# A change to a kernel

A Trainium2 kernel in Tile for eight cores. Each change is traced through the code before it is run; then its result is given, and at the end why.

## The inputs

From the reference program:

~~~python
D_MODEL = 1024
BATCH = 1
SEQ = 1024
DEPTH = 2
CTX_LEN = 256
GRID_W = 64
BLOCK = 128
WINDOW = 128
ROPE_BASE = 10000.0
EPS = 1e-6
NEG_INF = -1e30
H_A = 8
HKV_A = 2
G_A = H_A // HKV_A
HD_A = 64
SCALE_A = HD_A ** -0.5
H_B = 8
Q_LORA = 384
KV_LORA = 256
NOPE_B = 64
ROPE_B = 32
V_B = 64
SCALE_B = (NOPE_B + ROPE_B) ** -0.5
W_C = 512
CONV_K = 3
W_BRANCH = 512
IN_SIZES = (H_A * HD_A, HKV_A * HD_A, HKV_A * HD_A, W_BRANCH,
            Q_LORA, KV_LORA, ROPE_B, W_BRANCH,
            W_C, W_C, W_C, W_BRANCH,
            D_MODEL, D_MODEL, D_MODEL)
D_IN = sum(IN_SIZES)
kernel_name = "hybrid_gated_branch_diffusion_trunk"
_drawn_inputs = setup_float32
def setup_float32(seed: int = 0) -> dict:
    key = jax.random.key(0)
    ks = jax.random.split(key, 17)
    f32 = jnp.float32
    def nrm(k, shape, scale):
        return jax.random.normal(k, shape, f32) * scale
    return {
        "x": nrm(ks[0], (BATCH, SEQ, D_MODEL), 1.0),
        "c": nrm(ks[1], (BATCH, D_MODEL), 1.0),
        "ctx": nrm(ks[2], (BATCH, CTX_LEN, D_MODEL), 1.0),
        "c_ctx": nrm(ks[3], (D_MODEL,), 1.0),
        "w_mod": nrm(ks[4], (DEPTH, D_MODEL, 3 * D_MODEL), 0.5 * D_MODEL ** -0.5),
        "b_mod": nrm(ks[5], (DEPTH, 3 * D_MODEL), 0.01),
        "g_pre": 1.0 + nrm(ks[6], (DEPTH, D_MODEL), 0.05),
        "g_post": 1.0 + nrm(ks[7], (DEPTH, D_MODEL), 0.05),
        "w_in": nrm(ks[8], (DEPTH, D_MODEL, D_IN), D_MODEL ** -0.5),
        "sink": nrm(ks[9], (DEPTH, H_A), 1.0),
        "g_qa": 1.0 + nrm(ks[10], (DEPTH, Q_LORA), 0.05),
        "w_qb": nrm(ks[11], (DEPTH, Q_LORA, H_B * (NOPE_B + ROPE_B)), Q_LORA ** -0.5),
        "g_kva": 1.0 + nrm(ks[12], (DEPTH, KV_LORA), 0.05),
        "w_kvb": nrm(ks[13], (DEPTH, KV_LORA, H_B * (NOPE_B + V_B)), KV_LORA ** -0.5),
        "conv_w": nrm(ks[14], (DEPTH, CONV_K, W_C), CONV_K ** -0.5),
        "w_branch": nrm(ks[15], (DEPTH, 3, W_BRANCH, D_MODEL), W_BRANCH ** -0.5),
        "w_o": nrm(ks[16], (DEPTH, D_MODEL, D_MODEL), D_MODEL ** -0.5),
    }
def setup_float32(seed=0):
    import zlib
    import numpy as np
    out = dict(_drawn_inputs(seed))
    spreads = {}
    factors = {'b_mod': 3.01, 'g_post': 2.71, 'sink': 8.0, 'g_qa': 8.0, 'g_kva': 8.0}
    for name, (base, spread) in spreads.items():
        noise = np.random.default_rng([zlib.crc32(name.encode()), seed]).standard_normal(out[name].shape)
        drawn = base * np.exp(spread * noise) if base else spread * noise
        out[name] = jnp.asarray(drawn.astype(out[name].dtype))
    for name, factor in factors.items():
        out[name] = (out[name] * factor).astype(out[name].dtype)
    return out
def setup_inputs():
    return {k: jnp.asarray(v).astype(jnp.bfloat16) for k, v in setup_float32(0).items()}
~~~

## The kernel

This version passes the check below. Parts that the changes do not touch are left out, as marked.

~~~python
import numpy as np
import ml_dtypes
import concourse.bass as bass
from concourse import mybir
from concourse.kernels.custom_comms.mesh import tile_mesh_allgather_device, tile_mesh_alltoall_device
F16 = mybir.dt.float16
BF = mybir.dt.bfloat16
F32 = mybir.dt.float32
ALU = mybir.AluOpType
ACTF = mybir.ActivationFunctionType
AX = mybir.AxisListType.X
GROUPS = [list(range(8))]
EPS = 1e-6
TK = 160
# ... lines 15 to 27 left out
def _tables():
# ... lines 29 to 44 left out
    for r in range(8):
# ... lines 46 to 49 left out
        S = np.concatenate([np.tile(sb[:, t], (2, 1)), np.zeros((32, 32))], 1)
# ... lines 51 to 61 left out
    for hh in range(2):
# ... lines 63 to 77 left out
    E = np.concatenate([rot, rot2, rot, rot2], 0).T.copy()
    return tab, tq, msk.astype(ml_dtypes.bfloat16), perm.astype(np.float16), E
def kernel(tc, ins, outs):
    nc = tc.nc
    V, A, P, T = nc.vector, nc.scalar, nc.gpsimd, nc.tensor
# ... lines 83 to 101 left out
    with es:
        cp = es.enter_context(tc.tile_pool(name="const", bufs=1))
        wp = es.enter_context(tc.tile_pool(name="wring", bufs=NW))
        ap = es.enter_context(tc.tile_pool(name="act", bufs=1))
        sp = es.enter_context(tc.tile_pool(name="scr", bufs=2))
# ... lines 107 to 109 left out
        pY = es.enter_context(tc.tile_pool(name="pY", bufs=1, space=bass.MemoryType.PSUM))
# ... lines 111 to 114 left out
            return pS.tile([128, 512], F32, name="S", tag="S")
# ... lines 116 to 149 left out
        def after(inst, name):
# ... lines 151 to 153 left out
        def wload(l, c0, n=512, gate=None):
            win = ins["w_in"][l].rearrange("(k p) c -> p k c", p=128)
            t = wtile()
            for k in (0, 2, 4, 6):
                i = dma(t[:, k:k + 2, 0:n], win[:, k:k + 2, c0:c0 + n])
                if gate is not None and k == 0:
                    after(i, gate)
            return t
        def wload_lat(l, gate=None):
# ... lines 163 to 166 left out
            if gate is not None:
                after(i, gate)
# ... lines 169 to 211 left out
        perm = cp.tile([128, 128], F16, name="perm")
# ... lines 213 to 219 left out
        every = ap.tile([128, 10, FR], F16, name="every")
# ... lines 221 to 224 left out
        A.activation(th[:], cT, ACTF.Tanh, scale=0.5)
        sc = ap.tile([128, 16], F32, name="sc")
        V.scalar_tensor_tensor(sc[:], th[:], 1.0, cT, ALU.add, ALU.mult)
        V.tensor_scalar(sc[:], sc[:], 0.5, None, ALU.mult)
        sc4 = ap.tile([128, 4, 8], F16, name="sc4")
        V.tensor_copy(out=sc4[:, 0:2, :], in_=sc[:].rearrange("p (c k) -> p c k", c=2))
        V.tensor_tensor(sc4[:, 2:4, :], sc[:].rearrange("p (c k) -> p c k", c=2), sc4[:, 0:2, :], ALU.subtract)
# ... lines 232 to 234 left out
        def mod_part(l):
# ... lines 236 to 240 left out
            tile_mesh_allgather_device(tc, allmod[l][:], mymod[:, l, :], "R c (j p) -> S (R c j) p", sizes={"j": 3},
                                       replica_groups=GROUPS, stream="mod%d" % l)
        class Gather:
            def __init__(self, out, src, stream, **pat):
                self.out, self.src, self.pat = out, src, pat
                self.cm = tc.collective(replica_groups=GROUPS, shared_outs=[out], sems=1, stream=stream)
                self.cc = self.cm.__enter__()
            def send(self):
# ... lines 249 to 251 left out
                self.cm.__exit__(None, None, None)
# ... lines 253 to 265 left out
        V.tensor_copy(out=vec[:], in_=pt[:, 0:90])
        cw = cp.tile([128, 2, 3, 4], F32, name="cw")
        V.tensor_copy(out=cw[:].rearrange("p a b c -> p (a b c)"), in_=pt[:, 128:152])
# ... lines 269 to 277 left out
        def mod_cols(l):
            ps = mmt()
            T.matmul(ps[:, 0:48], lhsT=allmod[l][:], rhs=sel[:], start=True, stop=True)
            V.tensor_tensor(modc[:, l, :, :], ps[:, 0:48].rearrange("p (g c) -> p g c", c=2),
                            bmod[:, l, :].unsqueeze(2).broadcast_to([128, 24, 2]), ALU.add)
            V.scalar_tensor_tensor(av[:, l], modc[:, l, 8:16, :], 1.0,
                                   gpre[:, l, :].unsqueeze(2).broadcast_to([128, 8, 2]), ALU.add, ALU.mult)
            V.tensor_tensor(gg[:, l], modc[:, l, 16:24, :],
                            gpost[:, l, :].unsqueeze(2).broadcast_to([128, 8, 2]), ALU.mult)
        def warm(n):
            ps = mmt()
            for _ in range(n):
                T.matmul(ps[:], lhsT=o1024[:], rhs=o1024[:, 0:1].broadcast_to([128, 512]), start=True, stop=True)
        def rms_stats(sq, nk, ones, eps, n):
# ... lines 292 to 295 left out
            A.activation(rs[:, 0:n], st[:, 0:n], ACTF.Abs_reciprocal_sqrt, bias=epsb[float(eps)])
            return rs
        def h_stats(a, b):
            n = b - a
            sq = sp.tile([128, 8, n], BF, name="sq", tag="sq" if n <= 64 else "yB")
            for k in (0, 4):
                A.activation(sq[:, k:k + 4, 0:n], xT[:, k:k + 4, a:b], ACTF.Square)
# ... lines 303 to 310 left out
        def h_gen(l, h, a, b, rs):
            n = b - a
            g = 2 if n > 64 else 4
            for k0 in range(0, 8, g):
                u = sp.tile([128, g, TK if g == 2 else 64], F32, name="xh", tag="mb")
                V.tensor_tensor(u[:, :, 0:n], xT[:, k0:k0 + g, a:b], rs[:, 0:n].unsqueeze(1).broadcast_to([128, g, n]), ALU.mult)
                for i in range(g):
                    k = k0 + i
                    for c, aa, bb in parts(a, b):
                        o, x_ = h[:, k, aa:bb], u[:, i, aa - a:bb - a]
                        if c == 0 and k % 2 == 1:
                            A.activation(o, x_, ACTF.Identity, bias=modc[:, l, k, c:c + 1], scale=av[:, l, k, c:c + 1])
                        else:
                            V.tensor_scalar(o, x_, av[:, l, k, c:c + 1], modc[:, l, k, c:c + 1], ALU.mult, ALU.add)
# ... lines 325 to 340 left out
        def lat_norm(l, mine, st):
            psA, psB, n, nq, a, b, bq = st
            sqa = sp.tile([128, 3, TK], BF, name="sqa", tag="sql")
            A.activation(sqa[:, 0:2, 0:n], psA[:, 0:2 * n].rearrange("p (i t) -> p i t", i=2), ACTF.Square)
# ... lines 345 to 348 left out
            if nq > 0:
                sqb = sp.tile([128, 3, TK], BF, name="sqb", tag="sql")
                A.activation(sqb[:, :, 0:nq], psB[:, 0:3 * nq].rearrange("p (i t) -> p i t", i=3), ACTF.Square)
# ... lines 352 to 354 left out
            A.copy(mine[64:128, O_KR + a:O_KR + b], ps[64:128, 0:n])
# ... lines 356 to 361 left out
        def akv_x(l, W, h, mine):
# ... lines 363 to 368 left out
            kA = sp.tile([128, 128], F16, name="kA", tag="kA", bufs=1)
            A.copy(kA[:], ps[:, 0:128])
            A.copy(mine[:, O_VA:O_VA + 128], ps[:, 128:256])
# ... lines 372 to 376 left out
        def akv_c(l, W, h, mine):
# ... lines 378 to 383 left out
            A.copy(mine[:, O_KA + 128:O_KA + 160], ps[:, 0:32])
            A.copy(mine[:, O_VAC:O_VAC + 32], ps[:, 32:64])
            mh = mine[:, O_H:O_H + 32].rearrange("p (k c) -> p k c", c=4)
            P.tensor_copy(out=mh[:, :, 2:4], in_=h[:, :, 128:160:31])
        def akv_rot(kA, t2, mine):
# ... lines 389 to 392 left out
            return V.tensor_tensor(mine[:, O_KA:O_KA + 128], t1[:], t2[:], ALU.add).ins.name
# ... lines 394 to 404 left out
        h = ap.tile([128, 8, TK], F16, name="h", tag="h")
        mine = ap.tile([128, FR], F16, name="mine", tag="mine")
# ... lines 407 to 413 left out
        lat_cc = Gather(every[:, 1:9, :], mine[:], "lat", repeat="R p f -> S p R f")
# ... lines 415 to 422 left out
        id16 = cp.tile([128, 128], F16, name="id16")
        dma(id16[:], id16_d[:, :])
# ... lines 425 to 428 left out
        nsink = cp.tile([128, 16], F32, name="nsink")
# ... lines 430 to 438 left out
        def layer(l, W, h, mine, Wn):
            last = l == 1
            N = 128 if last else TK
            pe = N / 1950.0
            rx = every[:, 1:9, :]
            if l == 0:
                V.tensor_scalar(nsink[:], sinkb[:], -1.0, None, ALU.mult)
# ... lines 446 to 462 left out
            def silu_units(wt, o):
                def evac(i0, g, pv):
                    t = sp.tile([128, 4, TK], F16, name="tz", tag="tz")
                    A.activation(t[:, 0:g, 0:N], pv, ACTF.Tanh, scale=0.5)
                    V.scalar_tensor_tensor(o[:, i0:i0 + g, 0:N], t[:, 0:g, 0:N], 1.0, pv, ALU.add, ALU.mult)
                return proj_units([(wt, i * 128) for i in range(4)], N, h, evac, G)
            def gate_units(wts, o):
                def evac(i0, g, pv):
                    A.activation(o[:, i0:i0 + g, 0:N], pv, ACTF.Tanh, scale=0.5)
                return proj_units([(wts[i // 4], (i % 4) * 128) for i in range(8)], N, h, evac, G)
            def at(shape, name, dt=F16, tag=None):
                return ap.tile(shape, dt, name=name, tag=tag or name)
            qA = at([128, 4, TK], "qA")
            qAr = at([128, 4, 128], "qAr")
            def qa_evac(i0, g, pv):
                A.activation(qA[:, i0:i0 + g, 0:N], pv, ACTF.Copy, scale=0.125)
            units.extend(proj_units([(W["qa"], i * 128) for i in range(4)], N, h, qa_evac, G))
            def qa_rot():
# ... lines 481 to 484 left out
                V.tensor_tensor(t2[:], qA[:, :, 0:128], tab[:, 0:128].unsqueeze(1).broadcast_to([128, 4, 128]), ALU.mult)
                V.tensor_tensor(t1[:], ps[:].rearrange("p (j t) -> p j t", j=4),
                                tab[:, 128:256].unsqueeze(1).broadcast_to([128, 4, 128]), ALU.mult)
                V.tensor_tensor(qAr[:], t1[:], t2[:], ALU.add)
            szA, szB, szC = at([128, 4, TK], "szA"), at([128, 4, TK], "szB"), at([128, 4, TK], "szC")
# ... lines 490 to 493 left out
            units.extend(silu_units(W["za"], szA))
            units.extend(silu_units(W["zc"], szC))
            bz = szC
            def bz_evac(i0, g, pv):
                V.tensor_tensor(bz[:, i0:i0 + g, 0:N], pv, szC[:, i0:i0 + g, 0:N], ALU.mult)
# ... lines 499 to 505 left out
            tga, tgb, tgc = at([128, 8, TK], "tga"), at([128, 8, TK], "tgb"), at([128, 8, TK], "tgc")
            units.extend(gate_units(W["ga"], tga))
            latc = at([128, 2, 8, 32], "latc")
            kx = at([128, 8, 128], "kx")
            kc = at([128, 8, 32], "kc")
            P.tensor_copy(out=kc[64:128], in_=rx[64:128, :, O_KR + 128:O_KR + 160])
            P.tensor_copy(out=latc[:], in_=rx[:, :, O_LK:O_LK + 2 * TK].rearrange("p r (k t) -> p k r t", k=2)[:, :, :, 128:160])
            A.copy(kx[64:128], rx[64:128, :, O_KR:O_KR + 128])
# ... lines 514 to 516 left out
            qx = at([128, 8, 128], "qx")
            qc = at([128, 8, 32], "qc")
            def kproj(r0, rn):
# ... lines 520 to 523 left out
                pv = ps[0:64, 0:rn * TK].rearrange("p (r t) -> p r t", r=rn)
                A.copy(kx[0:64, r0:r0 + rn, :], pv[:, :, 0:128])
                V.tensor_copy(out=kc[0:64, r0:r0 + rn, :], in_=pv[:, :, 128:160])
            def qproj(r0, rn):
# ... lines 528 to 531 left out
                pv = ps[:, 0:rn * N].rearrange("p (r t) -> p r t", r=rn)
                V.tensor_tensor(qx[:, r0:r0 + rn, :], pv[:, :, 0:128], tq[:, r0:r0 + rn, 0:128], ALU.mult)
                if not last:
                    V.tensor_tensor(qc[:, r0:r0 + rn, :], pv[:, :, 128:160], tq[:, r0:r0 + rn, 128:160], ALU.mult)
            def vproj(v):
# ... lines 537 to 541 left out
                A.copy(v[:, 0:8, :], ps[:].rearrange("p (t d) -> p t d", t=8))
# ... lines 543 to 561 left out
            vB = at([128, 10, 64], "vB")
# ... lines 563 to 567 left out
            hC = at([128, 8, 164], "hC")
# ... lines 569 to 576 left out
            kd = at([128, 2, 640], "kd")
            vwin = at([128, 3, 128], "vwin")
            vcT = at([128, 8, 32], "vcT")
# ... lines 580 to 589 left out
            NC = 130 if last else 164
            zz = at([128, 4, 164], "zz")
            ccs = at([128, 4, 164], "ccs")
            def cc_evac(i0, g, pv):
                A.copy(ccs[:, i0:i0 + g, 0:NC], pv)
            def uc_evac(i0, g, pv):
                V.tensor_tensor(zz[:, i0:i0 + g, 0:NC], pv, ccs[:, i0:i0 + g, 0:NC], ALU.mult)
            units.extend(proj_units([(W["cc"], i * 128) for i in range(4)], NC, hC, cc_evac, 2))
            units.extend(proj_units([(W["uc"], i * 128) for i in range(4)], NC, hC, uc_evac, 2))
            yzA, yzB, yzC = at([128, 4, TK], "yzA"), at([128, 4, TK], "yzB"), at([128, 4, TK], "yzC")
            def conv(i):
                def f():
                    cv = sp.tile([128, 164], F32, name="cv", tag="cv")
                    c1 = cv[:, 1:NC - 1]
                    V.tensor_scalar(c1, zz[:, i, 0:NC - 2], cw[:, l, 0, i:i + 1], None, ALU.mult)
                    for t in (1, 2):
                        V.scalar_tensor_tensor(c1, zz[:, i, t:NC - 2 + t], cw[:, l, t, i:i + 1], c1, ALU.mult, ALU.add)
# ... lines 607 to 622 left out
            def merge_units(bi, yz, tg, first, n):
# ... lines 624 to 626 left out
                for dt in range(8):
                    def f(dt=dt):
# ... lines 629 to 635 left out
                        if o == per - 1:
                            c0 = dt - o
                            pv = ps[:, 0:per * n].rearrange("p (i t) -> p i t", i=per)
                            ma = get_macc()[:, c0:c0 + per, 0:n]
                            if first:
                                V.scalar_tensor_tensor(ma, tg[:, c0:c0 + per, 0:n], 1.0, pv, ALU.add, ALU.mult)
                            else:
                                tmp = sp.tile([128, 4, 128], F32, name="mb", tag="mb")
                                tv = tmp[:].rearrange("p a b -> p (a b)")[:, 0:per * n].rearrange("p (i t) -> p i t", i=per)
                                V.scalar_tensor_tensor(tv, tg[:, c0:c0 + per, 0:n], 1.0, pv, ALU.add, ALU.mult)
                                P.tensor_tensor(ma, ma, tv, ALU.add)
# ... lines 647 to 651 left out
            units.append((0.0, lambda: mbox.update(done=True)))
            slow = []
            if not last:
                mn = ap.tile([128, FR], F16, name="mine", tag="mine")
                state["mn"] = mn
                cx = {}
                def bc(v):
                    return v.unsqueeze(2).broadcast_to([128, 8, 32])
# ... lines 660 to 662 left out
                def c_init():
# ... lines 664 to 667 left out
                    yo = sp.tile([128, 4, 32], F16, name="yo", tag="yo", bufs=1)
# ... lines 669 to 671 left out
                def c_merge(bi, yz, tg):
                    def f():
# ... lines 674 to 679 left out
                        V.scalar_tensor_tensor(t, tg[:, :, 128:160], 1.0, ps[:, 0:256].rearrange("p (i t) -> p i t", i=8),
                                               ALU.add, ALU.mult)
                        if bi == 1:
                            P.tensor_tensor(get_macc()[:, :, 128:160], get_macc()[:, :, 128:160], t, ALU.add)
                        else:
                            cx["m"] = sp.tile([128, 8, 32], F16, name="m16c", tag="m16c", bufs=1)
                            V.tensor_tensor(cx["m"][:], get_macc()[:, :, 128:160], t, ALU.add)
                    return f
                def c_out(half):
                    def f():
                        if half == 0:
                            cx["ps"] = mmt()
                        ps = cx["ps"]
                        for i in range(half * 4, half * 4 + 4):
                            for k in range(8):
                                T.matmul(ps[:, i * 32:(i + 1) * 32], lhsT=W["o"][half][:, k, (i % 4) * 128:(i % 4 + 1) * 128],
                                         rhs=cx["m"][:, k, :], start=(k == 0), stop=(k == 7))
                        if half == 1:
                            pv = ps[:, 0:256].rearrange("p (i t) -> p i t", i=8)
                            cx["sq"] = sp.tile([128, 8, 32], BF, name="sqc", tag="sqc")
                            A.activation(cx["sq"][:], pv, ACTF.Square)
                            cx["og"] = c_tmp()
                            V.tensor_tensor(cx["og"], pv, bc(gg[:, 0, :, 1]), ALU.mult)
# ... lines 703 to 708 left out
                def c_rs(ones, nk, eps):
                    rs = sp.tile([128, 32], F32, name="rsc", tag="rsc")
                    A.activation(rs[:], c_stat(ones, nk), ACTF.Abs_reciprocal_sqrt, bias=epsb[float(eps)])
                    return rs
                def c_res():
                    rs = c_rs(o1024, 8, 16 * EPS)
                    P.tensor_tensor(cx["og"], cx["og"], rs[:].unsqueeze(1).broadcast_to([128, 8, 32]), ALU.mult)
                    P.tensor_tensor(xT[:, :, 128:160], xT[:, :, 128:160], cx["og"], ALU.add)
                    cx["sq"] = sp.tile([128, 8, 32], BF, name="sqc", tag="sqc")
                    P.tensor_tensor(cx["sq"][:], xT[:, :, 128:160], xT[:, :, 128:160], ALU.mult)
                def c_h():
                    rs = c_rs(o1024, 8, EPS)
                    t = c_tmp()
                    P.tensor_tensor(t, xT[:, :, 128:160], rs[:].unsqueeze(1).broadcast_to([128, 8, 32]), ALU.mult)
                    P.tensor_tensor(t, t, bc(av[:, 1, :, 1]), ALU.mult)
                    cx["h"] = sp.tile([128, 8, 32], F16, name="hnc", tag="m16c", bufs=1)
                    P.tensor_tensor(cx["h"][:], t, bc(modc[:, 1, 0:8, 1]), ALU.add)
                def c_lat():
                    hh, wkv = cx["h"], Wn["kv"]
                    ps = mmt()
                    for k in range(8):
                        for i in range(2):
                            T.matmul(ps[:, i * 32:(i + 1) * 32], lhsT=wkv[:, k, i * 128:(i + 1) * 128], rhs=hh[:, k, :],
                                     start=(k == 0 and i == 0), stop=(k == 7), skip_group_check=True)
                        T.matmul(ps[:, 128:160], lhsT=Wn["kr"][:, k, :], rhs=hh[:, k, :], start=False, stop=(k == 7),
                                 skip_group_check=True)
                        T.matmul(ps[:, 64:96], lhsT=wkv[:, k, 256:384], rhs=hh[:, k, :], start=False, stop=(k == 7),
                                 skip_group_check=True)
                        T.matmul(ps[:, 96:128], lhsT=wkv[:, k, 384:512], rhs=hh[:, k, :], start=False, stop=(k == 7),
# ... lines 738 to 740 left out
                    A.copy(lc32[:, 0:5, :], ps[:, 0:160].rearrange("p (i t) -> p i t", i=5))
                    cx["sq"] = sp.tile([128, 8, 32], BF, name="sqc", tag="sqc")
                    P.tensor_tensor(cx["sq"][:, 0:2, :], lc32[:, 0:2, :], lc32[:, 0:2, :], ALU.mult)
                    cx["R"] = sp.tile([64, TK], F32, name="R", tag="R")
                    P.tensor_copy(out=cx["R"][0:32, 0:32], in_=lc32[0:32, 4, :])
                    P.memset(cx["R"][32:64, 0:32], 0.0)
                    P.tensor_copy(out=mn[:, O_KA + 128:O_KA + 160], in_=lc32[:, 2, :])
                    P.tensor_copy(out=mn[:, O_VAC:O_VAC + 32], in_=lc32[:, 3, :])
                def c_norm():
                    lc32 = cx["l"]
                    ps = mmt()
                    T.matmul(ps[:, 0:32], lhsT=Er[:], rhs=cx["R"][:, 0:32], start=True, stop=True)
                    A.copy(mn[64:128, O_KR + 128:O_KR + 160], ps[64:128, 0:32])
                    rs = c_rs(o256, 2, EPS)
                    for i in range(2):
                        P.tensor_scalar(lc32[:, i, :], lc32[:, i, :], gkva[:, 2 + i:3 + i], None, ALU.mult)
                        P.tensor_tensor(mn[:, O_LK + i * TK + 128:O_LK + i * TK + 160], lc32[:, i, :], rs[:], ALU.mult)
                slow = [c_init, c_merge(1, yzB, tgb), c_merge(0, yzA, tga), c_out(0), c_out(1)]
            nqt = 8 if last else 10
            lpB, nmB = at([128, 10, 3], "lpB", F32), at([128, 10, 3], "nmB", F32)
            lpA, nmA = at([128, 8, 3], "lpA", F32), at([128, 8, 3], "nmA", F32)
            V.memset(lpA[:], 1.0)
            V.tensor_copy(out=nmA[:, :, 2], in_=nsink[:, 8 * l:8 * l + 8])
            acc = {}
            ysend = at([64, 8, 128], "ysend")
            yR = at([64, 8, 128], "yR")
# ... lines 767 to 784 stand in the diff
                E.tensor_tensor(yv, yv, g[:, 0:n, 0:C].unsqueeze(3).broadcast_to([128, n, C, 64]), ALU.mult)
                if C == 3:
                    E.tensor_tensor(yv[:, :, 0, :], yv[:, :, 0, :], yv[:, :, 1, :], ALU.add)
                E.tensor_tensor(out, yv[:, :, 0, :], yv[:, :, C - 1, :], ALU.add)
            def b_job(t):
                C = 3 if t < 8 else 1
                grp, box = t // 4, {}
                def mk(c):
                    def f():
                        S = smt()
                        if t >= 8:
                            T.matmul(S[:, 0:256], lhsT=qcf[:, (t - 8) * 128:(t - 7) * 128], rhs=kcf, start=True, stop=True)
                            return S[:, 0:256]
                        q = qxf[:, t * 128:(t + 1) * 128]
                        if c < 2:
                            T.matmul(S[:], lhsT=q, rhs=kxf[:, c * 512:(c + 1) * 512], start=True, stop=True)
                            return S[:]
                        T.matmul(S[:, 0:256], lhsT=q, rhs=kcf, start=True, stop=True)
                        return S[:, 0:256]
                    def pv(prT):
                        if c == 0:
                            box["y"] = pY.tile([128, 192], F32, name="y", tag="Y")
                        y = box["y"]
                        k0, n = (4 * c, 4 if c < 2 else 2) if t < 8 else (8, 2)
                        for j in range(n):
                            T.matmul(y[:, c * 64:(c + 1) * 64], lhsT=prT[:, j * 128:(j + 1) * 128], rhs=vB[:, k0 + j, :],
                                     start=(j == 0), stop=(j == n - 1))
                        if c == C - 1:
# ... lines 813 to 819 stand in the diff
                n = 4 if grp < 2 else 2
                ts = slice(grp * 4, grp * 4 + n)
                y = acc["B", grp]
                y16 = sp.tile([128, 4, 64], F16, name="y16", tag="y16")
                acc["y16", grp] = y16
                if grp == 2:
                    rl = sp.tile([128, 2], F32, name="rl", tag="rl")
# ... lines 827 to 833 stand in the diff
                y16 = acc["y16", grp]
                pt = pT.tile([64, 4, 128], F16, name="pt", tag="T")
                for i in range(n):
                    T.transpose(pt[:, i, :], y16[:, i, :], id16[:])
                if grp == 2:
                    V.tensor_copy(out=ysc[:], in_=pt[:, 0:2, :].rearrange("p c (r t) -> p (c r) t", r=4))
                    yc_cc.send()
                    return
                V.tensor_copy(out=ysend[:, grp * 4:grp * 4 + 4, :], in_=pt[:])
                if grp == 1:
                    state["y"].send()
                    if not last:
                        state["cc"] = Gather(every[:, 1:9, :], mn[:], "lat", repeat="R p f -> S p R f")
            def open_y():
                while not last and "mod1" not in state:
                    c, f = units.pop(0)
                    f()
                state["y"] = Gather(yR[:], ysend[:], "y", rearrange="R p S t -> S p R t")
            def vctx_make():
                pt = pT.tile([128, 2, 128], F16, name="pt", tag="T")
                for kt in range(2):
                    T.transpose(pt[:, kt, :], vcT[:, kt * 4:(kt + 1) * 4, :].rearrange("p r t -> p (r t)"), id16[:])
                V.tensor_copy(out=vctx[:], in_=pt[:])
            def a_job(hh):
                kv, j, b, box = hh // 4, hh // 2, (hh % 2) * 64, {}
                def c0():
                    S = smt()
                    T.matmul(S[:, 0:384], lhsT=qAr[b:b + 64, j, :], rhs=kd[b:b + 64, kv, 0:384], start=True,
                             stop=False, skip_group_check=True)
                    T.matmul(S[:, 0:128], lhsT=id16[:], rhs=msk[:, 0:128], start=False, stop=False, skip_group_check=True)
                    T.matmul(S[:, 256:384], lhsT=id16[:], rhs=msk[:, 128:256], start=False, stop=True, skip_group_check=True)
                    return S[:, 0:384]
                def c1():
                    S = smt()
                    T.matmul(S[:, 0:256], lhsT=qAr[b:b + 64, j, :], rhs=kd[b:b + 64, kv, 384:640], start=True, stop=True)
                    return S[:, 0:256]
                def mk(c):
                    def pv(prT):
                        if c == 0:
                            box["y"] = pY.tile([128, 192], F32, name="y", tag="Y")
                        y = box["y"]
                        src, n = (vwin, 3) if c == 0 else (vctx, 2)
                        for k in range(n):
                            T.matmul(y[:, c * 64:(c + 1) * 64], lhsT=prT[:, k * 128:(k + 1) * 128],
                                     rhs=src[:, k, kv * 64:(kv + 1) * 64], start=(k == 0), stop=(k == n - 1))
                        if c == 1:
                            grp = hh // 4
# ... lines 881 to 891 stand in the diff
            def a_put(h0, n):
                y16 = acc["yA16", h0]
                pt = pT.tile([128, 512], F16, name="pt", tag="T")
                for i in range(n // 2):
                    T.transpose(pt[:, i * 128:(i + 1) * 128], y16[:, 2 * i:2 * i + 2, :].rearrange("p a d -> p (a d)"), id16[:])
# ... lines 897 to 904 stand in the diff
                        hh = half * 4 + i
                        b = (hh % 2) * 64
                        T.matmul(S[i * 32:(i + 1) * 32, 0:256], lhsT=qA[b:b + 64, hh // 2, 128:160],
                                 rhs=kd[b:b + 64, half, 384:640], start=True, stop=True, tile_position=(b, i * 32))
                    return S[:, 0:256]
                def pv(prT):
                    y = pY.tile([128, 192], F32, name="y", tag="Y")[:, 0:64]
                    for i in range(4):
                        for kt in range(2):
# ... lines 914 to 939 stand in the diff
                V.tensor_copy(out=yRo[64:128], in_=yR[:, 1::2, :])
# ... lines 941 to 953 stand in the diff
                b_job(5) + [lambda: b_send(0), lambda: a_mul(0, 4, P)] + a_job(4) + b_job(6) + [lambda: a_put(0, 4)] + b_job(7) + \
                a_job(5) + [lambda: b_mul(1, V)] + a_job(6)[0:1]
            tail6 = a_job(6)
            seq = []
            plan = plan[:-1] + tail6[0:1] + [lambda: b_send(1)] + tail6[1:] + [lambda: a_mul(4, 2, V)] + a_job(7)
            for c in plan:
                if isinstance(c, dict):
                    seq.append(c)
                else:
                    seq[-1]["after"].append(c)
            seq[-2]["after"].append(yzb_make)
            wsum = [sum(c["n"] for c in seq) - (4 if last else 14)]
            def fill_pt(w):
                if "done" not in mbox:
                    fill((sum(c for c, _ in units) - debt[0]) * w / max(wsum[0], w))
                else:
                    warm(1)
# ... lines 971 to 985 stand in the diff
                    n = c0["n"]
                    pt = pT.tile([128, 512], F16, name="pt", tag="T")
                    for k in range(n):
                        T.transpose(pt[:, k * 128:(k + 1) * 128], c0["pr"][:, k * 128:(k + 1) * 128], id16[:])
                    c0["prT"] = sp.tile([128, 512], F16, name="prT", tag="prT", bufs=3)
                    V.tensor_copy(out=c0["prT"][:, 0:n * 128], in_=pt[:, 0:n * 128])
                    fill_pt(n / 2)
                if cm is not None:
                    cm["pv"](cm["prT"])
                    for f in cm["after"]:
                        f()
                    if c0 is not None:
                        fill_pt(n / 2)
                if slow and "done" in mbox:
                    slow.pop(0)()
            a_mul(6, 2, V)
            a_put(4, 2)
            fill_all()
            a_put(6, 2)
            while slow:
                slow.pop(0)()
            A.activation(junk0[:], ept[:, 0:1], ACTF.Abs_reciprocal_sqrt)
            m16 = at([128, 8, 128], "m16", tag="ysend")
            def merge(a, b):
                n = b - a
                for c0 in (0, 4):
                    ps = mmt()
                    for i in range(4):
                        for k in range(4):
                            T.matmul(ps[:, i * n:(i + 1) * n], lhsT=W["br"][0][:, k, (c0 + i) * 128:(c0 + i + 1) * 128],
                                     rhs=yzA[:, k, a:b], start=(k == 0), stop=(k == 3))
                    pv = ps[:, 0:4 * n].rearrange("p (i t) -> p i t", i=4)
                    tmp = sp.tile([128, 4, 128], F32, name="mb", tag="mb")
                    tv = tmp[:, :, 0:n]
                    V.scalar_tensor_tensor(tv, tga[:, c0:c0 + 4, a:b], 1.0, pv, ALU.add, ALU.mult)
                    V.tensor_tensor(m16[:, c0:c0 + 4, a:b], get_macc()[:, c0:c0 + 4, a:b], tv, ALU.add)
            if last:
                merge(0, 128)
                fin = sp.tile([128, 1024], BF, name="fin", tag="yB")
                ss = sp.tile([128, 2], F32, name="ss", tag="ss")
                po = []
                for c in range(2):
# ... lines 1028 to 1031 left out
                    A.activation(j_[:], ps[:], ACTF.Square, accum_out=ss[:, c:c + 1])
                    po.append(ps)
                s1 = sp.tile([128, 1], F32, name="s1", tag="s1")
                V.tensor_tensor(s1[:], ss[:, 0:1], ss[:, 1:2], ALU.add)
                rf = sp.tile([128, 1], F32, name="rf", tag="rf")
                A.activation(rf[:], s1[:], ACTF.Abs_reciprocal_sqrt, bias=epsb[float(16 * EPS)], scale=1.0 / 1024)
                for c in range(2):
                    sl = slice(c * 512, (c + 1) * 512)
                    t = sp.tile([128, 512], F32, name="tf", tag="u", bufs=1)
                    V.scalar_tensor_tensor(t[:], po[c][:], rf[:], ggrow[:, sl], ALU.mult, ALU.mult)
                    V.tensor_tensor(fin[:, sl], t[:], xtok[:, sl], ALU.add)
                return fin
            hn = ap.tile([128, 8, TK], F16, name="h", tag="h")
            mn, lat_cc = state["mn"], state["cc"]
            def out_mm(a, b):
# ... lines 1047 to 1051 left out
                for c0 in (0, 4):
                    ps = smt()
                    for i in range(4):
                        for k in range(8):
                            T.matmul(ps[:, i * n:(i + 1) * n], lhsT=W["o"][c0 // 4][:, k, i * 128:(i + 1) * 128],
                                     rhs=m16[:, k, a:b], start=(k == 0), stop=(k == 7))
                    A.activation(sq[:, c0:c0 + 4, 0:n], ps[:, 0:4 * n].rearrange("p (i t) -> p i t", i=4), ACTF.Square)
                    for i in range(4):
                        def f(i=i, c0=c0, ps=ps):
                            A.activation(og[c0 // 4][:, i, 0:n], ps[:, i * n:(i + 1) * n], ACTF.Copy,
                                         scale=gg[:, l, c0 + i, (a >= 128) * 1:(a >= 128) * 1 + 1])
                        if c0 == 0:
# ... lines 1064 to 1069 left out
            def out_res(a, b, og, rs):
                n = b - a
                for c0 in (0, 4):
                    o = og[c0 // 4][:, :, 0:n]
                    V.tensor_tensor(o, o, rs[:, 0:n].unsqueeze(1).broadcast_to([128, 4, n]), ALU.mult)
                    V.tensor_tensor(xT[:, c0:c0 + 4, a:b], xT[:, c0:c0 + 4, a:b], o, ALU.add)
# ... lines 1076 to 1107 left out
            def xtok_unit(k0):
                def f():
# ... lines 1110 to 1112 left out
                    A.copy(xtok[:, k0 * 128:(k0 + 4) * 128], ps[:])
                return f
            def ggt_unit():
# ... lines 1116 to 1118 left out
                A.copy(ggT[:], ps[0:8, 0:128])
                P.tensor_tensor(ggrow[0:8, :].rearrange("p (k t) -> p k t", k=8), ggT[:].unsqueeze(1).broadcast_to([8, 8, 128]),
                                id32[0:8, 0:8].unsqueeze(2).broadcast_to([8, 8, 128]), ALU.mult)
            def ggrow_unit():
# ... lines 1123 to 1127 left out
                for c in range(2):
                    A.copy(ggrow[:, c * 512:(c + 1) * 512], pss[c][:])
# ... lines 1130 to 1135 left out
        tile_mesh_allgather_device(tc, allo, fin[:], "R p f -> S p R f", replica_groups=GROUPS)
        nc.sync.dma_start(out=outs[0][0].rearrange("(r p) d -> p r d", p=128), in_=allo)
~~~

## The check

Each version is built for the chip and then run in the instruction-level simulator with its race detector on. The run must end, and the outputs must be finite and agree with the reference within bounds. A version can fail by a data race, a semaphore race, a deadlock, NaN or inf, wrong values, a read of memory that it has not written, or a refusal by the build. The simulator fills memory that was never written with NaN and refuses most reads of bytes that still belong to an earlier tile. Tile gives a tile its slot at its first write; tiles of one tag take their slots in the order in which the code first writes them, while other ready work may be reordered; a deadlock over slots is found when the kernel is built.

## Change 1, to the kernel above

~~~diff
--- before.py
+++ after.py
@@ -767,18 +767,28 @@
             ysc, yRc = at([64, 8, 32], "ysc"), at([64, 8, 32], "yRc")
             vctx = at([128, 2, 128], "vctx")
             yc_cc = None if last else Gather(yRc[:], ysc[:], "yc", rearrange="R p S t -> S p R t")
-            def weights(nm3, l3, n, tag):
-                nf = sp.tile([128, 4], F32, name="nf", tag="nf" + tag)
-                V.tensor_reduce(nf[:, 0:n], nm3, axis=AX, op=ALU.min)
+            def weights(E, nm3, l3, n, tag):
+                nf = sp.tile([128, 4], F32, name="nf", tag="nf" + tag)[:, 0:n]
                 g = sp.tile([128, 4, 3], F32, name="g", tag="g" + tag)
                 gv = g[:, 0:n, :]
-                V.tensor_tensor(gv, nf[:, 0:n].unsqueeze(2).broadcast_to([128, n, 3]), nm3, ALU.subtract)
+                lf = sp.tile([128, 4, 3], F32, name="lf", tag="lf" + tag)[:, 0:n, :]
+                def bc3(v):
+                    return v.unsqueeze(2).broadcast_to([128, n, 3])
+                if E is V:
+                    V.tensor_reduce(nf, nm3, axis=AX, op=ALU.min)
+                else:
+                    P.tensor_tensor(nf, nm3[:, :, 0], nm3[:, :, 1], ALU.min)
+                    P.tensor_tensor(nf, nf, nm3[:, :, 2], ALU.min)
+                E.tensor_tensor(gv, bc3(nf), nm3, ALU.subtract)
                 A.activation(gv, gv, ACTF.Exp)
-                lf = sp.tile([128, 4, 3], F32, name="lf", tag="lf" + tag)
-                V.tensor_tensor(lf[:, 0:n, :], l3, gv, ALU.mult)
-                V.tensor_reduce(nf[:, 0:n], lf[:, 0:n, :], axis=AX, op=ALU.add)
-                V.reciprocal(nf[:, 0:n], nf[:, 0:n])
-                V.tensor_tensor(gv, gv, nf[:, 0:n].unsqueeze(2).broadcast_to([128, n, 3]), ALU.mult)
+                E.tensor_tensor(lf, l3, gv, ALU.mult)
+                if E is V:
+                    V.tensor_reduce(nf, lf, axis=AX, op=ALU.add)
+                else:
+                    P.tensor_tensor(nf, lf[:, :, 0], lf[:, :, 1], ALU.add)
+                    P.tensor_tensor(nf, nf, lf[:, :, 2], ALU.add)
+                V.reciprocal(nf, nf)
+                E.tensor_tensor(gv, gv, bc3(nf), ALU.mult)
                 return g
             def combine(E, out, y, g, n, C):
                 yv = y[:, 0:n, 0:64 * C].rearrange("p t (c d) -> p t c d", c=C)
@@ -813,7 +823,7 @@
                             if ("B", grp) not in acc:
                                 acc["B", grp] = sp.tile([128, 4, 192], F32, name="yB", tag="yB")
                             A.copy(acc["B", grp][:, t % 4, 0:64 * C], y[:, 0:64 * C])
-                    return dict(S=f, nm=nmB[:, t, c:c + 1], third=None, lp=lpB[:, t, c:c + 1],
+                    return dict(S=f, nm=nmB[:, t, c:c + 1], lp=lpB[:, t, c:c + 1],
                                 n=4 if (t < 8 and c < 2) else 2, pv=pv, after=[])
                 return [mk(c) for c in range(C)]
             def b_mul(grp, E):
@@ -827,7 +837,7 @@
                     V.reciprocal(rl[:], lpB[:, 8:10, 0])
                     V.tensor_tensor(y16[:, 0:2, :], y[:, 0:2, 0:64], rl[:].unsqueeze(2).broadcast_to([128, 2, 64]), ALU.mult)
                 else:
-                    g = weights(nmB[:, ts, :], lpB[:, ts, :], n, "B")
+                    g = weights(E, nmB[:, ts, :], lpB[:, ts, :], n, "B")
                     combine(E, y16[:, 0:n, :], y, g, n, 3)
             def b_send(grp):
                 n = 4 if grp < 2 else 2
@@ -881,11 +891,11 @@
                             if ("A", grp) not in acc:
                                 acc["A", grp] = sp.tile([128, 4, 128], F32, name="yA", tag="yA")
                             A.copy(acc["A", grp][:, hh % 4, :], y[:, 0:128])
-                    return dict(S=(c0, c1)[c], nm=nmA[:, hh, c:c + 1], third=None, lp=lpA[:, hh, c:c + 1], n=3 - c, pv=pv, after=[])
+                    return dict(S=(c0, c1)[c], nm=nmA[:, hh, c:c + 1], lp=lpA[:, hh, c:c + 1], n=3 - c, pv=pv, after=[])
                 return [mk(0), mk(1)]
             def a_mul(h0, n, E):
                 hs = slice(h0, h0 + n)
-                g = weights(nmA[:, hs, :], lpA[:, hs, :], n, "A")
+                g = weights(E, nmA[:, hs, :], lpA[:, hs, :], n, "A")
                 y16 = sp.tile([128, 4, 64], F16, name="yA16", tag="yA16")
                 acc["yA16", h0] = y16
                 combine(E, y16[:, 0:n, :], acc["A", h0 // 4][:, h0 % 4:h0 % 4 + n, :], g, n, 2)
@@ -897,8 +907,6 @@
                 V.tensor_tensor(yzA[:, h0 // 2:(h0 + n) // 2, 0:128], pt[:, 0:64 * n].rearrange("p (i t) -> p i t", i=n // 2),
                                 szA[:, h0 // 2:(h0 + n) // 2, 0:128], ALU.mult)
             def ac_job(half):
-                lc = sp.tile([128, 1], F32, name="lc", tag="lc")
-                nm = sp.tile([128, 1], F32, name="nmx", tag="nmx")
                 def c0():
                     S = smt()
                     for i in range(4):
@@ -914,26 +922,24 @@
                             T.matmul(y[i * 32:(i + 1) * 32, :], lhsT=prT[:, kt * 128 + i * 32:kt * 128 + (i + 1) * 32],
                                      rhs=vctx[:, kt, half * 64:half * 64 + 64], start=(kt == 0), stop=(kt == 1),
                                      tile_position=(0, i * 32))
-                    e1 = sp.tile([128, 1], F32, name="e1", tag="e1")
-                    V.tensor_tensor(e1[:], nm[:], skc[:, half:half + 1], ALU.subtract)
-                    A.activation(e1[:], e1[:], ACTF.Exp)
-                    V.tensor_tensor(lc[:], lc[:], e1[:], ALU.add)
-                    r = sp.tile([128, 1], F32, name="rc", tag="rc")
-                    V.reciprocal(r[:], lc[:])
-                    yc16 = sp.tile([128, 64], F16, name="yc16", tag="yc16")
-                    V.tensor_scalar(yc16[:], y, r[:], None, ALU.mult)
-                    def done():
-                        pz = pY.tile([128, 192], F32, name="y", tag="Y")[:, 0:64]
-                        for i in range(4):
-                            b = (i % 2) * 64
-                            T.matmul(pz[b:b + 64, (i // 2) * 32:(i // 2) * 32 + 32], lhsT=yc16[:], rhs=id16[:, i * 32:(i + 1) * 32],
-                                     start=True, stop=True, tile_position=(0, b))
-                        V.tensor_tensor(yzA[:, half * 2:half * 2 + 2, 128:160], pz.rearrange("p (i t) -> p i t", i=2),
-                                        szA[:, half * 2:half * 2 + 2, 128:160], ALU.mult)
-                    acc["done", half] = done
-                return [dict(S=c0, third=skc[:, half:half + 1], nm=nm[:], lp=lc[:], n=2, pv=pv, after=[])]
-            def ac_done(half):
-                return lambda: acc["done", half]()
+                    if half == 0:
+                        acc["yC"] = sp.tile([128, 2, 64], F32, name="yC", tag="sqc")
+                    A.copy(acc["yC"][:, half, :], y)
+                return [dict(S=c0, nm=nmC[:, half, 0:1], lp=lpC[:, half, 0:1], n=2, pv=pv, after=[])]
+            def ac_mul():
+                g = weights(P, nmC[:], lpC[:], 2, "A")
+                y16 = sp.tile([128, 4, 64], F16, name="yA16", tag="yA16")
+                acc["yC16"] = y16
+                P.tensor_tensor(y16[:, 0:2, :], acc["yC"][:], g[:, 0:2, 0:1].broadcast_to([128, 2, 64]), ALU.mult)
+            def ac_put():
+                pz = pY.tile([128, 192], F32, name="y", tag="Y")
+                for half in range(2):
+                    for i in range(4):
+                        b = (i % 2) * 64
+                        T.matmul(pz[b:b + 64, half * 64 + (i // 2) * 32:half * 64 + (i // 2) * 32 + 32],
+                                 lhsT=acc["yC16"][:, half, :], rhs=id16[:, i * 32:(i + 1) * 32],
+                                 start=True, stop=True, tile_position=(0, b))
+                V.tensor_tensor(yzA[:, :, 128:160], pz[:, 0:128].rearrange("p (i t) -> p i t", i=4), szA[:, :, 128:160], ALU.mult)
             def yzb_make():
                 yRo = at([128, 4, 128], "yRo", tag="ccs")
                 V.tensor_tensor(yzB[0:64, :, 0:128], yR[:, 0::2, :], szB[0:64, :, 0:128], ALU.mult)
@@ -941,13 +947,16 @@
                 V.tensor_tensor(yzB[64:128, :, 0:128], yRo[64:128], szB[64:128, :, 0:128], ALU.mult)
                 units.extend(merge_units(1, yzB, tgb, False, 128))
             if not last:
-                skc = at([128, 2], "skc", F32)
+                nmC, lpC = at([128, 2, 3], "nmC", F32), at([128, 2, 3], "lpC", F32)
+                P.memset(lpC[:, :, 1:2], 1.0)
+                P.memset(lpC[:, :, 2:3], 0.0)
                 for i in range(4):
                     for half in range(2):
-                        V.tensor_copy(out=skc[i * 32:(i + 1) * 32, half:half + 1],
-                                      in_=nsink[i * 32:(i + 1) * 32, half * 4 + i:half * 4 + i + 1])
+                        c = half * 4 + i
+                        P.tensor_copy(out=nmC[i * 32:(i + 1) * 32, half, 1:3],
+                                      in_=nsink[i * 32:(i + 1) * 32, c:c + 1].broadcast_to([32, 2]))
                 plan = b_job(8) + b_job(9) + b_job(0) + [lambda: b_mul(2, V), vctx_make] + ac_job(0) + [lambda: b_send(2)] + \
-                    b_job(1) + [ac_done(0)] + ac_job(1) + a_job(0) + [ac_done(1)]
+                    ac_job(1) + [ac_mul] + b_job(1) + a_job(0) + [ac_put]
             else:
                 plan = b_job(0) + b_job(1) + [vctx_make] + a_job(0)
             plan += b_job(2) + a_job(1) + b_job(3) + a_job(2) + [lambda: b_mul(0, P)] + b_job(4) + a_job(3) + [open_y] + \
@@ -971,15 +980,13 @@
                 wsum[0] -= w
             def get(i):
                 return seq[i] if 0 <= i < len(seq) else None
-            for i in range(-2, len(seq) + 1):
-                c2, c1, c0, cm = get(i + 2), get(i + 1), get(i), get(i - 1)
+            for i in range(-3, len(seq) + 1):
+                c2, c1, c0, cm = get(i + 3), get(i + 2), get(i), get(i - 1)
                 if c2 is not None:
                     c2["ps"] = c2["S"]()
                 if c1 is not None:
                     S = c1["ps"]
                     V.tensor_reduce(c1["nm"], S, axis=AX, op=ALU.max, negate=True)
-                    if c1["third"] is not None:
-                        V.tensor_tensor(c1["nm"], c1["nm"], c1["third"], ALU.min)
                     c1["pr"] = sp.tile([128, 512], F16, name="pr", tag="pr", bufs=3)
                     A.activation(c1["pr"][:, 0:S.shape[-1]], S, ACTF.Exp, bias=c1["nm"], accum_out=c1["lp"])
                 if c0 is not None:
~~~

### Trace

1. The hunks in order:
 - `weights` gains an engine argument. On P, two `tensor_tensor` steps stand in for each reduce; tags nf/g/lf are kept.
 - `b_job` and `a_job` drop the key `third`; `b_mul` and `a_mul` pass E on.
 - `ac_job` drops lc, nmx, e1, rc and yc16. It now copies y into `yC` [128,2,64] F32 under tag `sqc`, and uses nmC and lpC.
 - New `ac_mul` (tags nfA, gA, lfA, yA16) and `ac_put` (one pY tile for both halves).
 - `skc` becomes nmC and lpC [128,2,3]; the plan puts `ac_job(1)` directly after `ac_job(0)`.
 - The loop starts at -3, S is issued three items ahead, and max/exp run two ahead.

2. `weights` on P. Is every operand legal for GpSimd? nmB, lpB, nmA, lpA, nmC, lpC, nf, g and lf are all SBUF tiles in F32. The Trainium skill (PSUM page) bars GpSimd from PSUM, and none of these is there. `nm3[:, :, 0]` is [128,n] with a 12-byte step, matching nf's [128,n]. `bc3(nf)` is [128,n,3], matching gv. The min of three slots equals the old reduce, and the sum of three equals the old add-reduce. The repeated `nf` use on P keeps each partition on its own core, and Tile orders the read after the write. `A.activation` and `V.reciprocal` between them are ordinary tile dependencies. Whether GpSimd takes `ALU.min` is not stated by the Trainium skill, which lists add, mul and max style elementwise work. No printed line forbids it, and a small doubt stays.

3. Does removal of `third` change the running of the other jobs? For b and a jobs it was None, so its branch was never taken. For `ac_job` it was -sink, taken into nm by min. Now nm is -max of the scores alone, in nmC slot 0, and the sink is merged in `weights`.

4. Arithmetic of `ac_mul`. Slots of nm3: 0 = -m, 1 and 2 = -s. nf = min(-m, -s) = -M. g0 = exp(m - M), g1 = g2 = exp(s - M). lpC slots are (l, 1.0, 0.0), so the sum is l·g0 + g1, and the returned weight is g0 over that sum. The old version divided y, already scaled by M, by lc + exp(s - M). The two are equal. With the sinks scaled by 8, every exponent is at most 0 and the sum is positive, since the greatest term has weight exp(0) and l is at least about 1. No inf arises.

5. Who writes nmC and lpC before the first read? Slots 1 and 2 of nmC come from eight P copies: i = 0..3 covers partitions 0-31 up to 96-127, and halves 0 and 1. The source column `half * 4 + i` is within nsink's first 8, right for layer 0. nsink is written in layer 0 by `V.tensor_scalar(nsink[:], sinkb[:], -1.0, ...)`, earlier in the code. Slots 1 and 2 of lpC come from the two memsets. Slot 0 of both comes from the loop for half 0 and half 1 (reduce and `accum_out`). All 6 columns are written on all 128 partitions before `ac_mul`.

6. Index check of the plan in layer 0: item 0 is b8, 1 b9, 2-4 b0, 5 ac0, 6 ac1, 7-9 b1, 10-11 a0. `vctx_make` hangs on item 4 and runs at i=5; ac0's pv runs at i=6 and ac1's at i=7, so vctx exists. `ac_mul` hangs on item 6, runs at i=7 after ac1's pv, and both `A.copy` into yC precede it. ac1's exp ran at i=4. `ac_put` hangs on item 11 and runs at i=12, after `ac_mul`.

7. The first trips. i=-3: S(0), and nothing else. i=-2: S(1), max/exp(0). i=-1: S(2), max/exp(1). i=0: S(3), max/exp(2), transposes of 0. i=1: S(4), max/exp(3), transposes of 1, pv of 0. At i=len-1, c2 and c1 are None; at i=len only pv of the last runs. Every item passes S, exp, transpose, pv in that order.

8. Does the extra step overrun `pr` with bufs=3? At step i, pr(i+2) is first written and takes the slot of pr(i-1). The transposes reading pr(i-1) were emitted at step i-1, so the slot's release precedes it. Live at that moment are pr(i), pr(i+1), pr(i+2): exactly three. A cycle would need pr(i-1) read later than the write of pr(i+2), and it is not. prT is made at step i and read at i+1, as before.

9. S slots. At step i, S(i+3) is written while S(i+2) waits for its exp; S(i+1) was consumed at step i-1. Two are live, as in the old loop, where S(i+2) and S(i+1) were. The number of pS buffers is left out, but demand is unchanged.

10. Can S now read unwritten data, being issued a step earlier? ac0's S reads qA and kd at i=2 instead of 3, and ac1's at i=3 instead of 7. The producers of kd and the calls that drain `units` before the loop stand on left-out lines. The printed qA units are queued ahead of the b projections that item 0 already needs. Nothing printed shows a producer in an `after` list between the two positions. For layer 1, a_job(0) is item 6, and its S moves from i=4 to i=3 under the same condition. This remains an unseen ground, not a finding.

11. pY has one buffer. ac0's y is freed by `A.copy`, then ac1's likewise, then b1's y spans items 7-9. `ac_put` comes after a0's `A.copy` has read its y. No second pY tile is written while one is still to be read, so no slot cycle arises.

12. `ac_put` layout. For half 1, i=3: b=64, columns 64+32=96..127; `(i t)` index 3 equals half*2 + i//2, the old target yzA chunk. lhsT [128,64] and rhs [128,32] give [64,32], matching the slice. All eight matmuls are single start/stop with disjoint outputs. The bits they clear (PSUM page of the Trainium skill) do not touch data, and none accumulates. The eight blocks fill 128 partitions by 128 columns, all that V then reads, with one PSUM operand.

13. Tags. yC is 2·64·4 = 512 bytes, and the sqc tiles are 8·32·2 = 512, so the tag's size stays. The slow-stage sqc tiles come after `ac_mul`'s read of yC. yA16 in first-write order: yC16, (0,4), (4,2), (6,2). Slot 0 goes to (4,2) after `ac_put`, slot 1 to (6,2) after `a_put(0, 4)`; both readers come earlier in code. gA, nfA and lfA are consumed within each mul. Growth in `ap` is two tiny tiles against several removed.

14. yzA columns 128:160 are now written for both halves at item 11. The reader `c_merge(0, yzA, tga)` is in `slow`, which starts only when `mbox` is done. szA was already read earlier by the former `ac_done(0)`.

15. Weighing. No fault appears. The riskiest new access is pr(i+2) taking the third slot, closed by the transposes of item i-1 at the previous step. Remaining doubt lies with unseen producers of kd and the GpSimd min. The forecast is a pass.

Verdict before the run: it passes the check (chance of passing: 85 in 100).

### Result

The version was refused by the build.

~~~text
AssertionError: tensor_tensor on nc.gpsimd: min with in0 dt.float32, in1 dt.float32 and out dt.float32 has no Pool-engine datapath: with a floating-point out the Pool engine runs only pow, or add, subtract and mult on floating-point inputs (neuron-cc: NCC_IBIR766 "the Pool engine only supports pow/add/subtract/mult for float TensorTensor", or NCC_IXCG966 / NCC_IXCG083 when in0 is a 32- or 64-bit integer); use nc.vector.tensor_tensor
~~~

## Trying a fix

The build refuses a `tensor_tensor` on `nc.gpsimd` with `min` and float32 for in0, in1 and out; for a float output the Pool engine runs only pow, or add, subtract and mult on float inputs. Step 2 left this open as a small doubt. The change set it off in `weights`: when `E` is P, its `else` branch takes two `P.tensor_tensor(..., ALU.min)` over F32 tiles. `b_mul(0, P)`, `a_mul(0, 4, P)` and `ac_mul` all reach them. The other P steps there are subtract, mult and add, and no other printed Pool line uses min or max. A repair can supply the minimum from another engine. The `V.tensor_reduce` of the first branch already does so for the same operands, so it can serve all callers and leave the rest on P.

~~~diff
--- before.py
+++ after.py
@@ -775,9 +775,5 @@
                 def bc3(v):
                     return v.unsqueeze(2).broadcast_to([128, n, 3])
-                if E is V:
-                    V.tensor_reduce(nf, nm3, axis=AX, op=ALU.min)
-                else:
-                    P.tensor_tensor(nf, nm3[:, :, 0], nm3[:, :, 1], ALU.min)
-                    P.tensor_tensor(nf, nf, nm3[:, :, 2], ALU.min)
+                V.tensor_reduce(nf, nm3, axis=AX, op=ALU.min)
                 E.tensor_tensor(gv, bc3(nf), nm3, ALU.subtract)
                 A.activation(gv, gv, ACTF.Exp)
~~~

Both Pool `min` calls are gone, and every remaining Pool arithmetic step in `weights` is one that the message allows. The reduce covers [128,n,3] into [128,n] for n of 2 or 4, as the kernel did before, and adds no tile. P's subtract now waits for V's reduce, an ordinary dependency without a cycle. The refusal came early, so a slot deadlock or race from the deeper loop or `ac_put` could have stayed hidden; the recounted slots and tags make that unlikely. Chance of passing: 86 in 100.

The patched version passed the check.

The run confirms that the two Pool min calls were the only refusal and that the deeper loop, `ac_mul` and `ac_put` pass the check behind it; the patched version was not run on a chip. The patch cures the fault for the check. It gives up only the min on Pool: the subtract, the multiplies and the split add stay there. The printed code shows no other place to mend.

## Why change 1 failed

The rule comes from the builder's assertion: it looks at the engine, the ALU op and the dtypes of a `tensor_tensor`, and a `tensor_tensor` min with a float output has no Pool form. Before the change every printed min ran on Vector, as the reduce in `weights` and as the `V.tensor_tensor` against `third` in the loop, so the rule did not come into play.

On a chip. The build refuses this version, so no program exists and nothing reaches a chip.

The trace in hindsight. Step 2 went wrong. It reached the two lines, wrote that the Trainium skill "lists add, mul and max style elementwise work", and closed with "No printed line forbids it, and a small doubt stays". That closes on the absence of a rule. The skill's table row naming max advises VectorE and against GPSIMD, so it grants neither max nor min to Pool.

The printed code offered a hint: every visible Pool `tensor_tensor` in the kernel before the change is an add or mult, such as `P.tensor_tensor(ma, ma, tv, ALU.add)`, while the min stood on V. A new op on an engine that no printed line had run it on deserved the main weight.

Step 15 then called "pr(i+2) taking the third slot" the riskiest access and left the min as remaining doubt. The patched version keeps that access and passed. Step 13 says "two tiny tiles against several removed"; `nmC` and `lpC` replace `skc` in `ap`, but the several removed tiles were in `sp`.

To carry over. When a change moves float32 elementwise work from Vector to Pool, check each ALU op by itself: a float-output `tensor_tensor` on Pool builds only for pow, or for add, subtract and mult on floating-point inputs, so such a `tensor_tensor` min must stay on Vector.
